# A change to a kernel

A Trainium2 kernel in raw Bass. Each change is traced through the code before it is run; then its result is given, and at the end why.

## The inputs

From the reference program:

~~~python
D_MODEL = 1024
BATCH = 1
SEQ = 1024
DEPTH = 1
PLE_DIM = 256
HG_WIDTH = D_MODEL // 2
HG_KDIM = 128
HG_HEADS = HG_WIDTH // HG_KDIM
HG_VDIM = HG_WIDTH // HG_HEADS
HG_CHUNK = 64
FOX_WIDTH = D_MODEL // 2
FOX_HDIM = 64
FOX_HEADS = FOX_WIDTH // FOX_HDIM
FOX_BLOCK = 128
D_FF = 4 * D_MODEL
N_IN = 4 * HG_WIDTH + 3 * FOX_WIDTH + FOX_HEADS + 2 * D_MODEL
LN_EPS = 1e-5
RMS_EPS = 1e-6
DEEPNORM_ALPHA = (2.0 * DEPTH) ** 0.25
DEEPNORM_BETA = (8.0 * DEPTH) ** -0.25
kernel_name = "hybrid_hgrn2_fox_deepnorm_block"
_drawn_inputs = setup_inputs
def setup_inputs(seed: int = 0) -> dict:
    key = jax.random.key(seed)
    ks = jax.random.split(key, 20)
    f32 = jnp.float32
    nrm = lambda k, shape, s: jax.random.normal(k, shape, f32) * s
    beta = DEEPNORM_BETA
    return {
        "x": nrm(ks[0], (BATCH, SEQ, D_MODEL), 1.0),
        "p": nrm(ks[1], (DEPTH, BATCH, SEQ, PLE_DIM), 1.0),
        "ln0_g": 1.0 + nrm(ks[2], (D_MODEL,), 0.02),
        "ln0_b": nrm(ks[3], (D_MODEL,), 0.02),
        "w_in": nrm(ks[4], (DEPTH, D_MODEL, N_IN), D_MODEL ** -0.5),
        "hg_lb": nrm(ks[5], (DEPTH + 1, HG_WIDTH), 1.0),
        "hg_norm_g": 1.0 + nrm(ks[6], (DEPTH, HG_WIDTH), 0.02),
        "fox_fb": jnp.linspace(1.0, 4.0, FOX_HEADS, dtype=f32)[None, :] + nrm(ks[7], (DEPTH, FOX_HEADS), 0.1),
        "w_a": nrm(ks[8], (DEPTH, HG_WIDTH, D_MODEL), beta * HG_WIDTH ** -0.5),
        "w_b": nrm(ks[9], (DEPTH, FOX_WIDTH, D_MODEL), beta * FOX_WIDTH ** -0.5),
        "w_o": nrm(ks[10], (DEPTH, D_MODEL, D_MODEL), beta * D_MODEL ** -0.5),
        "ln1_g": 1.0 + nrm(ks[11], (DEPTH, D_MODEL), 0.02),
        "ln1_b": nrm(ks[12], (DEPTH, D_MODEL), 0.02),
        "w_ff1": nrm(ks[13], (DEPTH, D_MODEL, D_FF), beta * D_MODEL ** -0.5),
        "w_ff2": nrm(ks[14], (DEPTH, D_FF, D_MODEL), beta * D_FF ** -0.5),
        "w_pg": nrm(ks[15], (DEPTH, D_MODEL, D_MODEL), D_MODEL ** -0.5),
        "w_p": nrm(ks[16], (DEPTH, PLE_DIM, D_MODEL), beta * PLE_DIM ** -0.5),
        "ln2_g": 1.0 + nrm(ks[17], (DEPTH, D_MODEL), 0.02),
        "ln2_b": nrm(ks[18], (DEPTH, D_MODEL), 0.02),
    }
def setup_inputs(seed=0):
    import zlib
    import numpy as np
    out = dict(_drawn_inputs(seed))
    spreads = {}
    factors = {'ln0_g': 2.819,
     'ln0_b': 2.917,
     'hg_lb': 6.58,
     'hg_norm_g': 30.343,
     'ln1_g': 7.846,
     'ln1_b': 8.111,
     'ln2_g': 23.703,
     'ln2_b': 23.957,
     'fox_fb': 2.685,
     'w_pg': 3.901}
    for name, (base, spread) in spreads.items():
        noise = np.random.default_rng([zlib.crc32(name.encode()), seed]).standard_normal(out[name].shape)
        drawn = base * np.exp(spread * noise) if base else spread * noise
        out[name] = __import__('jax').numpy.asarray(drawn.astype(out[name].dtype))
    for name, factor in factors.items():
        out[name] = (out[name] * factor).astype(out[name].dtype)
    return out
~~~

## The kernel

This version passes the check below. Parts that the changes do not touch are left out, as marked.

~~~python
from contextlib import ExitStack
import numpy as np
import concourse.bass as bass
from concourse import mybir
F32 = mybir.dt.float32
F32R = mybir.dt.float32r
BF16 = mybir.dt.bfloat16
U8 = mybir.dt.uint8
ALU = mybir.AluOpType
ACT = mybir.ActivationFunctionType
P = 128
S = 1024
D = 1024
KD = D // P
TT = S // P
HALF = 512
# ... lines 17 to 30 left out
C_HQ, C_HF, C_HI, C_HGATE = 0, 512, 1024, 1536
# ... lines 32 to 76 left out
WHI, WLO = 3, 7
XHI, XLO = 11, 19
PG_X, PG_G0, PG_B0 = 27, 38, 39
PG_HQ, PG_HB, PG_HK, PG_GATE = 27, 29, 31, (33, SPARE)
PG_AB, PG_S, PG_KT, PG_ST, PG_T1, PG_T2, PG_T3 = 34, 36, 37, 38, 39, 40, 41
PG_VHG, PG_YA = 42, 46
# ... lines 83 to 89 left out
PG_YAH, PG_YAL, PG_YBH, PG_YBL = (50, 51, 13, 14), (52, 53, 17, 18), (19, 20, 21, 22), (23, 24, 25, 26)
# ... lines 91 to 101 left out
SLOT = {1: 11, 2: 12, 5: 8, 6: 5, 3: 9, 7: 21, 4: 22}
PG_P1, PG_U5, PG_U2 = 25, 26, 19
PG_SQ, PG_TO = (13, 15), (17, 23)
XB, XB_LO = 43, 47
XT, XT_LO = 27, 35
XB22, XB22_LO = 52, 6
PG_ACC = [4, 52, 10, 53, 20, 6, 51, 7]
FW_SLOT = [(0, 1), (2, 3), (11, 12), (8, 5), (9, 21), (22, 19)]
PG_RS = 31
# ... lines 111 to 126 left out
for _c in range(len(CHUNKS)):
    PARTS[_c] = BESIDE.get(_c, (WHI + _c % 4, WLO + _c % 4))
# ... lines 129 to 180 left out
def block_kernel(nc, x, p, ln0_g, ln0_b, w_in, hg_lb, hg_norm_g, fox_fb, w_a, w_b, w_o, ln1_g, ln1_b,
                 w_ff1, w_ff2, w_pg, w_p, ln2_g, ln2_b, c_ident, c_causal, c_masks,
                 h_scratch, c_scratch, pw_scratch, acc_scratch, act_scratch, out):
    with ExitStack() as ctx:
        sb = lambda name, shape, dt: ctx.enter_context(nc.sbuf_tensor(name, shape, dt))
        sem = lambda name: ctx.enter_context(nc.semaphore(name))
        def view(name, dt, runs, stack):
            found, page = {}, 0
            while page < NPAGES:
                n = runs.get(page, 1)
                t = stack.enter_context(nc.sbuf_tensor(f"{name}{page}", [P, n * 1024], dt))
                for i in range(n):
                    found[page + i] = (t, i * 1024)
                page += n
            return found
        with ExitStack() as plain:
            f32_pages = view("page", F32, {0: 11, 11: 8, 19: 8, 27: 8, 35: 8, 43: 8, 51: 3}, plain)
        f32r_pages = view("parts", F32R, {0: 3, WHI: 8, XHI: 8, XLO: 8, XT: 8, XT_LO: 8, XB: 8, 51: 3}, ctx)
        def F(page, off=0, n=1024):
            t, at = f32_pages[page + off // 1024]
            return t[:, at + off % 1024:at + off % 1024 + n]
        def R(page, off=0, n=1024):
            t, at = f32r_pages[page]
            return t[:, at + off:at + off + n]
        ident = sb("ident", [P, P], F32)
        ones = sb("ones", [P, P], F32)
# ... lines 207 to 226 left out
        dense = [ctx.enter_context(nc.psum_tensor(f"dense{i}", [P, 2 * HALF], F32)) for i in range(2)]
        mixA = ctx.enter_context(nc.psum_tensor("mixA", [P, 2 * HALF], F32))
        mixB = ctx.enter_context(nc.psum_tensor("mixB", [P, 2 * HALF], F32))
        bankM = [mixA[:, 0:HALF], mixA[:, HALF:], mixB[:, 0:HALF], mixB[:, HALF:]]
        banks = [t[:, i * HALF:(i + 1) * HALF] for t in (*dense, mixA, mixB) for i in range(2)]
        ident_in, consts_in, rows_in, cols_in = sem("ident_in"), sem("consts_in"), sem("rows_in"), sem("cols_in")
        const_set, lb_mx, lb_exp, lb_ready = sem("const_set"), sem("lb_mx"), sem("lb_exp"), sem("lb_ready")
        x_in = [sem(f"x_in{t}") for t in range(TT)]
        w_landed = [sem(f"w_landed{i}") for i in range(2)]
        w0_landed = [sem(f"w0_landed{i}") for i in range(4)]
        w0_hi, w0_split = sem("w0_hi"), sem("w0_split")
        w_hi, w_hi_act, w_split = sem("w_hi"), sem("w_hi_act"), sem("w_split")
        mm_done = sem("mm_done")
        dve_step, act_step = sem("dve_step"), sem("act_step")
        var_ready, rs_est = sem("var_ready"), sem("rs_est")
        h_ready, h_turned, h_hi, h_split = sem("h_ready"), sem("h_turned"), sem("h_hi"), sem("h_split")
# ... lines 243 to 255 left out
        c_lin, c_abs, c_log, c_ready, c_stored = (
            sem("c_lin"), sem("c_abs"), sem("c_log"), sem("c_ready"), sem("c_stored"))
# ... lines 258 to 279 left out
        prod_done, cp_done, cd_done = sem("prod_done"), sem("cp_done"), sem("cd_done")
        sig_ready, acc_ready = sem("sig_ready"), sem("acc_ready")
        acc_stored = [sem(f"acc_stored{i}") for i in range(NPG)]
        sq_ready, to_ready = sem("sq_ready"), sem("to_ready")
        act_stored = [sem(f"act_stored{i}") for i in range(2)]
        f_sum, f_hi, f_split, fx_hi, fx_split, fx0_split = (
            sem("f_sum"), sem("f_hi"), sem("f_split"), sem("fx_hi"), sem("fx_split"), sem("fx0_split"))
        f_done, f_out = sem("f_done"), sem("f_out")
        fin_turned, ln2_scale, ln2_z, ln2_zg, fin_pool, fin_dve = (
            sem("fin_turned"), sem("ln2_scale"), sem("ln2_z"), sem("ln2_zg"), sem("fin_pool"), sem("fin_dve"))
        fw_in, acc_in, AFTER_X = x_in[0:6], x_in[6:8], 16
        early_in, fr_in, AFTER_W0, AFTER_EARLY = w0_landed, w0_landed, 32, 64
        fx_in, AFTER_NEGC = negc_in, 64
        rows2_in, AFTER_ROWS = rows_in, 32
        out_stored, AFTER_PW = pw_stored + pw_in, 64
# ... lines 295 to 300 stand in the diff
            JOB[name] = len(FREED)
            SET.append((1 - SET[-1] if SET else 0) if on is None else on)
            BANK.append(0)
            earlier = [j for j in range(len(FREED)) if SET[j] == SET[-1]]
            BEFORE.append(earlier[-1] if earlier else None)
            for c in range(chunk - 3, chunk + 1) if name[0] in ("vhg", "vfx") else (chunk,):
                USED_BY[c] = len(FREED)
            FREED.append(freed)
            CHUNK_OF.append(chunk)
        for t in range(TT):
            job(("vhg", t), C_VHG + 3, (v_ready, t + 1))
        job(("f", 0), 4, (f_exp, 1))
        job(("q", 0), 5, (q_ready, 1))
        for n in range(NHG):
            c = 6 + 3 * n
# ... lines 316 to 339 left out
        def out_of(*name):
            return dense[SET[JOB[name]]]
        def o_bank(G):
            return dense[1][:, (G % 2) * HALF:(G % 2) * HALF + 2 * P]
        def done(eng, *name):
            eng.wait_ge(mm_done, JOB[name] + 1)
        kview = lambda w: w.rearrange("a (k p) n -> p (a k) n", p=P)
        w_views = {"in": kview(w_in), "o": kview(w_o), "pg": kview(w_pg), "p": kview(w_p),
                   "ff1": kview(w_ff1), "ff2": kview(w_ff2), "a": kview(w_a), "b": kview(w_b)}
        ff2_rows = w_ff2.rearrange("a (j k p) n -> p k (a j) n", k=2, p=P)
        x_t = x.rearrange("a (t p) d -> (a t) p d", p=P)
        out_t = out.rearrange("a (t p) d -> (a t) p d", p=P)
        def qk_rows(e):
            return slice(64 * e, 64 * e + 64), slice(64 - 64 * e, 128 - 64 * e)
        def v_part(t, lo, view_):
            v = view_(PG_VS[t]).rearrange("q (n c f) -> q n c f", n=NPAIR, c=4)
            return v[:, :, 1:3, :] if lo else v[:, :, 0::3, :]
        def pt_part(G, lo, at=0, to=None):
            i = G % 8
            v = R(PG_PTL2 if lo else PG_PTH2, 0, 2048).rearrange("q (j n) -> q j n", n=2 * P)
            return v[:, at:i + 1 if to is None else to, (i % 2) * P:(i % 2) * P + P]
        def vtile(page, t):
            return F(page + t // 2, (t % 2) * HG, HG)
# ... lines 363 to 368 stand in the diff
            return v.rearrange("q (k n) -> q k n", k=n)
        x_raw = tiles(F(PG_XRAW, 0, KD * 1024), 8)
        b_hi, b_lo = tiles(R(XB, 0, 4096), 8), tiles(R(XB_LO, 0, 4096), 8)
        tr_all = tiles(F(XT_LO, 0, 8192), 16)
        t_hi_all, t_lo_all = tiles(R(XT, 0, 8192), 16), tiles(R(XT_LO, 0, 8192), 16)
        b22_hi_all, b22_lo_all = tiles(R(XB22, 0, 2048), 4), tiles(R(XB22_LO, 0, 2048), 4)
        def x_part(i, k, lo):
            page = {1: XB, 2: XB + 2, 3: XB22, 5: XT, 6: XT + 2, 7: XT + 4, 4: XT + 6}[i]
            if lo:
                page = {XB22: XB22_LO}.get(page, page + (XB_LO - XB if page >= XB else XT_LO - XT))
            return R(page + k // 2, (k % 2) * HALF, HALF)
        def rw_block(q, m, k):
            return F(PG_RW[q % 2], 0, 2048).rearrange("q (k n) -> q k n", k=8)[:, 4 * k - 4:4 * k, P * m - P:P * m]
        def slot_half(q, i, lo, view_=None):
# ... lines 383 to 385 left out
        def half(page, n):
            return F(page + n // 2, (n % 2) * HALF, HALF)
# ... lines 388 to 399 left out
        def _(sp):
            def load_chunk(c):
# ... lines 402 to 408 left out
                page, landed = (PG_W0 + c, w0_landed[c]) if c < 4 else (raw_page(c), w_landed[c % 2])
                k4 = [F(page, 0, HALF), F(page, HALF, HALF)]
                if kind == "ab":
                    src = [w_views["a"][:, 0:4, at:at + P], w_views["b"][:, 0:4, at:at + P]]
                elif kind == "p":
                    src = [w_views["p"][:, k, at:at + HALF] for k in range(2)]
                elif c < 4:
                    src = [w_views[kind][:, 2 * c + i, C_HI:C_HI + HALF] for i in range(2)]
                else:
                    src = [w_views[kind][:, 4 * i:4 * i + 4, at:at + P] for i in range(2)]
                for dst, s in zip(k4, src):
                    if len(s.shape) == 3:
                        dst = dst.rearrange("q (k n) -> q k n", k=s.shape[1])
                    sp.dma_start(dst, s).then_inc(landed, 16)
            def load_negc(hh):
# ... lines 424 to 430 stand in the diff
                    for t in range(4, TT):
                        sp.dma_start(F(PG_X + t), x_t[t]).then_inc(x_in[t], 16)
                if c == 5:
                    sp.dma_start(F(PG_T3, 0, P), c_causal).then_inc(consts_in, 16)
                    sp.dma_start(F(PG_T2, 0, LEVELS * P), c_masks.rearrange("q a n -> q (a n)")).then_inc(consts_in, 16)
                    with nc.allow_non_contiguous_dma(reason="a few hundred words, once"):
                        for i in range(2):
                            sp.dma_start(lbl[:, i, :], hg_lb[i].rearrange("(h q) -> q h", q=P)).then_inc(cols_in, 16)
                        sp.dma_start(ng[:, :], hg_norm_g[0].rearrange("(h q) -> q h", q=P)).then_inc(cols_in, 16)
                        sp.dma_start(fb[0:NFX, :], fox_fb.rearrange("a h -> h a")).then_inc(cols_in, 16)
                if c == 25:
                    sp.wait_ge(c_ready, 1)
                    sp.dma_start(c_scratch[:, :], F(PG_CROW)[0:NFX, :]).then_inc(c_stored, 16)
                    sp.wait_ge(c_stored, 16)
# ... lines 445 to 448 left out
                if c == C_O + 4:
# ... lines 450 to 452 left out
                    sp.dma_start(F(PG_G1), row(ln1_g[0, :])).then_inc(rows1_in, 16)
                    sp.dma_start(F(PG_B1), row(ln1_b[0, :])).then_inc(rows1_in, 16)
# ... lines 455 to 562 left out
            for w in range(6, len(FW)):
                if w == 24:
                    for i in range(2):
                        sp.wait_ge(act_stored[i], 32 * 8)
                    sp.dma_start(F(PG_G2), row(ln2_g[0, :])).then_inc(rows2_in, 16)
                    sp.dma_start(F(PG_B2), row(ln2_b[0, :])).then_inc(rows2_in, 16)
# ... lines 569 to 589 left out
        def _(pool):
            def split_head(hh, done_):
# ... lines 592 to 596 left out
                if hh == 0:
                    pool.wait_ge(mm_done, JOB["crow",] + 1)
# ... lines 599 to 609 left out
            for j in range(4):
                pool.wait_ge(w0_hi, j + 1)
                for at in (0, HALF):
                    ins = nc.gpsimd.tensor_tensor(R(WLO + j, at, HALF), F(PG_W0 + j, at, HALF),
                                                  R(WHI + j, at, HALF).bitcast(F32), ALU.subtract)
                ins.then_inc(w0_split, 1)
            for c in range(4, C_END):
# ... lines 617 to 624 left out
                elif LAST_IN[c] is not None:
# ... lines 626 to 731 left out
        def _(pe):
            mm = nc.tensor.matmul
            def three_pass(out2, whi, wlo, xhi2, xlo2, first, last):
                for o, x_ in zip(out2, xhi2):
                    mm(o, whi, x_, start=first, stop=False)
                for o, x_ in zip(out2, xlo2):
                    mm(o, whi, x_, start=False, stop=False)
                for o, x_ in zip(out2, xhi2):
                    ins = mm(o, wlo, x_, start=False, stop=last)
                return ins
            def one_pass(n, out2, whi, wlo, xhi2, xlo2, first, last):
                for o, x_ in zip(out2, xlo2 if n == 1 else xhi2):
                    ins = mm(o, wlo if n == 2 else whi, x_, start=first and n == 0, stop=last and n == 2)
                return ins
            def begin(j):
                if CHUNK_OF[j] >= 4:
                    pe.wait_ge(w_split, CHUNK_OF[j] - 3)
                if BEFORE[j] is not None:
                    pe.wait_ge(*FREED[BEFORE[j]])
            def end(ins, j):
                ins.then_inc(mm_done, 1)
            def halves(ap):
                return [ap[:, 0:HALF], ap[:, HALF:2 * HALF]]
            def feature_job(name, col, stride, acts_hi, acts_lo, ready=None, cut=halves, thirds=False):
                j = JOB[name]
                begin(j)
                hi, lo = PARTS[CHUNK_OF[j]]
                if hi == lo:
                    for k in range(KD):
                        xs = halves(acts_hi[k]) + halves(acts_lo[k])
                        for n, (o, x_) in enumerate(zip(2 * halves(dense[SET[j]][:, :]), xs)):
                            ins = mm(o, R(hi, k * P, P), x_, start=k == 0 and n < 2, stop=k == KD - 1 and n >= 2)
                        if k == KD - 1:
                            end(ins, j)
# ... lines 766 to 768 left out
                out2 = [o[:, 0:xs[0].shape[-1]] for o in halves(dense[SET[j]][:, :])[BANK[j]:][:len(xs)]]
                K = len(acts_hi)
                for k in range(K):
                    if ready is not None:
# ... lines 773 to 781 left out
                        ins = three_pass(out2, *parts)
                    if k == K - 1:
                        end(ins, j)
                    yield
            h_hi_p = [R(XHI + k) for k in range(KD)]
            h_lo_p = [R(XLO + k) for k in range(KD)]
            def value_job(name, t, between=None):
                j = JOB[name, t]
                begin(j)
                wide = lambda base, k: R(base, 0, 4096).rearrange(
                    "q (s n) -> q s n", s=4)[:, :, k * P:(k + 1) * P]
                out1 = dense[SET[j]][:, 0:HALF]
                if name == "vfx":
                    out1 = out1.rearrange("q (s n) -> q s n", s=4)
                else:
# ... lines 797 to 814 stand in the diff
                dst = (mixA, mixB)[t % 2]
                pe.wait_ge(h_ready, t + 1)
                if t >= 2:
                    pe.wait_ge(h_split, t - 1)
                for k in range(KD):
# ... lines 820 to 826 stand in the diff
                for _ in std(name):
                    pass
            def hg_step(n, i):
                par = n % 2
                if i < 2:
                    pe.wait_ge(kd_ready, n + 1)
                    if n:
                        pe.wait_ge(rs_ready, 2 * (n - 1) + i + 1)
                    for c in range(4 * i, 4 * i + 4):
                        ins = nc.tensor.transpose(bankM[i][:, (c % 4) * P:(c % 4 + 1) * P],
                                                  F(PG_T2, c * P, P), ident[:, :])
                    ins.then_inc(kt_turned, 1)
                elif i < 2 + HL:
                    hl = i - 2
                    lv, hf = hl // 2, hl % 2
# ... lines 842 to 846 left out
                    for c in range(4):
                        if lv < LEVELS - 1:
# ... lines 849 to 852 left out
                            ins = mm(o, both, late, start=True, stop=True)
                        else:
                            at = hf * HALF + c * P
                            ins = mm(bankM[hf][:, c * P:(c + 1) * P], F(PG_HK + par, at, P), F(PG_HQ + par, at, P),
                                     start=True, stop=True)
                    ins.then_inc(lvl_done, 1)
                elif i < 4 + HL:
# ... lines 860 to 863 left out
                    for c in range(4 * u, min(4 * u + 4, TT - 1)):
                        ins = mm(bankM[u][:, (c % 4) * P:(c % 4 + 1) * P], F(PG_KT, c * P, P),
                                 vtile(PG_VHG, c)[:, n * P:(n + 1) * P], start=True, stop=True)
                    ins.then_inc(upd_done, 1)
                elif i < 6 + HL:
# ... lines 869 to 872 left out
                    for c in range(4 * hf, 4 * hf + 4):
                        o = bankM[2 + hf][:, (c % 4) * P:(c % 4 + 1) * P]
                        ins = mm(o, vtile(PG_VHG, c)[:, n * P:(n + 1) * P], F(PG_S, c * P, P),
                                 start=True, stop=c == 0)
                        if c:
                            ins = mm(o, F(PG_ST, c * P, P), F(PG_T1, c * P, P), start=False, stop=True)
                    ins.then_inc(o_done, 1)
                else:
                    hf = i - 6 - HL
                    pe.wait_ge(sq_done, 2 * n + hf + 1)
                    mm(bankM[hf], mean_w[:, :], F(PG_T3, hf * HALF, HALF), start=True,
# ... lines 884 to 900 left out
            def scores(G):
# ... lines 902 to 913 left out
                for at in range(0, L, HALF):
                    cols = slice(at, max(at + 2 * P, min(L, at + HALF)))
                    last = L <= at + HALF
                    mm(mixA[:, cols], R(PG_QS[e], i * P, P), R(PG_KS[e])[:, cols], start=True, stop=False)
                    mm(mixA[:, cols], R(PG_QS[e], i * P, P), R(PG_KL[e])[:, cols], start=False, stop=not last)
                mm(mixA[:, L - P:L], identb[:, :], causal[:, :], start=False, stop=True,
                   ).then_inc(qk_done, 1)
            def turn_probs(G):
                i = G % 8
                pe.wait_ge(p_scaled, NHG + G + 1)
                for at, to in turn_pieces(G):
                    if G:
                        pe.wait_ge(pt_split, TURNED[G] - (to <= 4 and len(turn_pieces(G - 1)) == 2))
                    for j in range(at, to):
                        ins = nc.tensor.transpose(mixB[:, j * P:(j + 1) * P], F(score_page(G), j * P, P), ident[:, :])
                    ins.then_inc(p_turned, 1)
            def weigh_values(m):
# ... lines 931 to 936 left out
                for j in range(last + 1):
                    v = R(PG_VS[j], hh * P, P)
                    mm(o_bank(m), v, R(PG_PTH2 + j // 4, (j % 4) * 2 * P, 2 * P), start=j == 0, stop=False)
                    ins = mm(o_bank(m), v, R(PG_PTL2 + j // 4, (j % 4) * 2 * P, 2 * P), start=False, stop=j == last)
# ... lines 941 to 962 left out
            def turn_embeddings():
                pe.wait_ge(pe_in, 16)
                pe.wait_ge(pt_split, TURNED[16 * NPAIR])
                for k in range(2):
                    for t in range(TT):
                        ins = nc.tensor.transpose((mixA, mixB)[k][:, t * P:(t + 1) * P],
# ... lines 969 to 979 left out
            def turn_h1(t):
# ... lines 981 to 989 left out
                for k in range(KD):
                    ins = nc.tensor.transpose(mixB[:, k * P:(k + 1) * P], F(PG_R[t % 3], k * P, P), ident[:, :])
# ... lines 992 to 1010 left out
            def seven(o, page, i):
                for k in range(4):
                    hi, lo = R(page, k * P, P), R(page, HALF + k * P, P)
                    mm(o, hi, x_part(i, k, False), start=k == 0, stop=False)
                    mm(o, hi, x_part(i, k, True), start=False, stop=False)
                    ins = mm(o, lo, x_part(i, k, False), start=False, stop=k == 3)
# ... lines 1017 to 1064 left out
            def down(w, cols):
# ... lines 1066 to 1075 left out
                for j in range(8):
# ... lines 1077 to 1085 left out
                    mm(o[:, cols], hi, xh, start=j == 0, stop=False)
                    mm(o[:, cols], hi, xl, start=False, stop=False)
                    ins = mm(o[:, cols], lo, xh, start=False, stop=j == 7)
                ins.then_inc(f_done, 1)
            def turn_result(r):
# ... lines 1091 to 1095 left out
                t = RESULT[r]
                for k in range(KD):
                    ins = nc.tensor.transpose(dense[r % 2][:, k * P:(k + 1) * P], F(PG_ACC[k], t * P, P), ident[:, :])
                ins.then_inc(fin_turned, 1)
            for w in range(LAST4):
                down(w, slice(0, HALF))
            for half_ in range(2):
                for d in range(4):
                    down(LAST4 + d, slice(half_ * 256, half_ * 256 + 256))
                    turns = {(0, 0): (0,), (0, 1): (1,), (0, 2): (2,), (0, 3): (3,), (1, 0): (4,), (1, 2): (5,),
                             (1, 3): (6, 7)}.get((half_, d), ())
                    for r in turns:
                        turn_result(r)
        @block.scalar
        def _(act):
# ... lines 1111 to 1118 stand in the diff
            act.wait_ge(const_set, 4)
            def own_step(ins):
                count[0] += 1
                ins.then_inc(act_step, 1)
                act.wait_ge(act_step, count[0])
            def rstd_estimate(tile):
                i = tile % 2
                act.wait_ge(var_ready, tile + 1)
                own_step(A(rstd[:, i, 0:1], mv[:, i, 1:2], ACT.Ln, bias=eps[:, 0:1]))
                A(rstd[:, i, 0:1], rstd[:, i, 0:1], ACT.Exp, scale=-0.5).then_inc(rs_est, 1)
            x_hi_all = R(XHI, 0, KD * 1024).rearrange("q (k n) -> q k n", k=KD)
            def store_values(page, name, t, count):
                done(act, name, t)
                nc.scalar.copy(vtile(page, t), out_of(name, t)[:, 0:HG]).then_inc(v_ready, 1)
            def tokens_high(t):
                act.wait_ge(h_turned, t + 1)
# ... lines 1135 to 1144 stand in the diff
            for t in range(1, TT + 1):
                if t + 1 < TT:
                    rstd_estimate(t + 1)
                if t < TT:
                    tokens_high(t)
                store_values(PG_VHG, "vhg", t - 1, 0)
            def neg_exp(page, sem_, *name):
                done(act, *name)
                A(F(page), out_of(*name)[:, :], ACT.Exp, scale=-1.0).then_inc(sem_, 1)
            def sig_exp(page, *name):
                done(act, *name)
                own_step(A(F(page), out_of(*name)[:, :], ACT.Exp, scale=-1.0))
            def sig_log(page):
                own_step(A(F(page), F(page), ACT.Ln, bias=1.0))
            def sig_end(page, sem_):
                A(F(page), F(page), ACT.Exp, scale=-1.0).then_inc(sem_, 1)
            def sigmoid(page, sem_, *name):
                done(act, *name)
                A(F(page), out_of(*name)[:, :], ACT.Sigmoid).then_inc(sem_, 1)
# ... lines 1164 to 1175 left out
            def scaled_copy(page, sem_, scale, *name):
                done(act, *name)
                nc.scalar.mul(F(page), out_of(*name)[:, :], scale).then_inc(sem_, 1)
# ... lines 1179 to 1199 left out
            for n in range(NHG):
                nxt = n + 1
                q_page, b_page = PG_HQ + nxt % 2, PG_HB + nxt % 2
                for hl in range(HL):
                    if n == 0 or hl >= 2:
                        level_exp(n, hl)
                    if hl < 2:
                        act.wait_ge(kt_turned, 2 * n + hl + 1)
                        nc.scalar.copy(F(PG_KT, hl * HALF, HALF), bankM[hl]).then_inc(kt_done, 1)
# ... lines 1209 to 1253 left out
            def head_high(hh, k):
                n, e = hh // 2, hh % 2
                own, other = qk_rows(e)
                act.wait_ge(fq_ready, n + 1)
                act.wait_ge(fk_ready, n + 1)
                if hh >= 2:
                    act.wait_ge(qk_done, 8 * (hh - 1))
                raw = F(PG_FK)[own, :] if k else F(PG_FQ[n % 2])[own, :]
                dst = R(PG_QS[e])[own, :] if k == 0 else R(PG_KS[e])[own if k == 1 else other, :]
                nc.scalar.copy(dst, raw).then_inc(qk_hi, 1)
            for k in range(3):
                head_high(0, k)
            tmp = F(PG_XP)[0:NFX, :]
            done(act, "crow")
            nc.scalar.copy(tmp, out_of("crow")[LOW_AT:LOW_AT + NFX, :]).then_inc(c_low, 1)
# ... lines 1269 to 1275 stand in the diff
                    act.wait_ge(c_stored, 16)
                nc.scalar.copy(v_part(t, False, R), out_of("vfx", t)[:, 0:HG].rearrange(
                    "q (n c f) -> q n c f", n=NPAIR, c=2)).then_inc(v_ready, 1)
                if t < 3:
                    head_high(1, t)
            def stream_out(k):
                if k >= 5:
                    act.wait_ge(qk_lo, NHG + 2 * (6 if k == 5 else 8))
                    if k == 7:
                        act.wait_ge(qk_done, 8 * 7)
                    neg_exp(G_PAGES[k - 5], gx_exp, "gx", k - 5)
                elif k % 2 == 0:
                    n = k // 2 + 1
                    act.wait_ge(qk_lo, NHG + 4 * n)
# ... lines 1290 to 1300 left out
            def high_parts(G):
# ... lines 1302 to 1304 left out
                for p, (at, to) in enumerate(turn_pieces(g)):
                    act.wait_ge(p_turned, TURNED[g] + p + 1)
                    nc.scalar.copy(pt_part(g, False, at, to), mixB[:, at * P:to * P].rearrange(
                        "q (j n) -> q j n", n=P)).then_inc(pt_done, 1)
            for G in range(16 * NPAIR + 4):
# ... lines 1310 to 1324 left out
                if G >= 4 and G % 2 == 0:
# ... lines 1326 to 1328 left out
                    nc.scalar.copy(F(PG_YB[m // 8], (m % 4) * 2 * P, 2 * P)[own, :], o_bank(m)[other, :]).then_inc(o_moved, 1)
# ... lines 1330 to 1336 left out
            for k in range(4):
                if k == 2:
                    done(act, "gx", 15)
                nc.scalar.copy(R(PG_YAH[k]), F(PG_YA + k)).then_inc(y_hi, 1)
            sigmoid(G_PAGES[15], gx_exp, "gx", 15)
            act.wait_ge(o_ready, 8 * NPAIR)
            for k in range(4):
                nc.scalar.copy(R(PG_YBH[k]), F(PG_YB[k])).then_inc(y_hi, 1)
            for m in range(KD - 1):
                act.wait_ge(m_sum, m + 1)
                nc.scalar.copy(R(PG_GA[m]), F(PG_M1 + 2 * (m % 2))).then_inc(y_hi, 1)
            for hf in range(2):
                act.wait_ge(m_sum, KD + hf)
                nc.scalar.copy(R(PG_GA[KD - 1], hf * HALF, HALF),
                               F(PG_M1 + 2 * ((KD - 1) % 2), hf * HALF, HALF)).then_inc(y_hi, 1)
            nc.scalar.preload_act_table_set("natural_log_exp_and_others")
            def pe_parts():
                for k in range(2):
                    act.wait_ge(pe_turned, k + 1)
                    nc.scalar.copy(R(PG_PTH + k), (mixA, mixB)[k][:, :]).then_inc(pe_hi, 1)
            def h1_high(t):
                cols = slice(t * P, (t + 1) * P)
                mixed = mixB[:, :].rearrange("q (k n) -> q k n", k=KD)
# ... lines 1360 to 1362 left out
                nc.scalar.copy(x_raw[:, :, cols], mixed).then_inc(h1_raw, 1)
                if t < 4:
                    nc.scalar.copy(b_hi[:, :, cols], mixed).then_inc(h1_hi, 1)
                else:
                    act.wait_ge(h1_raw, t + 1)
                    nc.scalar.copy(b22_hi_all[:, :, (t - 4) * P:(t - 3) * P], x_raw[:, 4:8, cols]).then_inc(b22_hi, 1)
            def t_high(t):
# ... lines 1370 to 1372 left out
                nc.scalar.copy(t_hi_all[:, :, tt], tr_all[:, :, tt]).then_inc(t_hi, 1)
            for h in range(2):
                for m in range(KD):
                    done(act, "mix", h, m)
                    nc.scalar.copy(F(PG_MIX + m, h * HALF, HALF),
                                   out_of("mix", h, m)[:, 0:HALF]).then_inc(mix_ready, 1)
                    c = C_O + 8 * h + m + 4
                    if c in HI_BY_ACT:
                        act.wait_ge(w_landed[c % 2], 32 * (c // 2 - 1))
                        nc.scalar.copy(R(PARTS[c][0]), F(RAW + c % 2)).then_inc(w_hi_act, 1)
# ... lines 1383 to 1397 left out
            def early_high(e, i):
# ... lines 1399 to 1403 left out
                nc.scalar.copy(R(EARLY_SLOT[e][i - 1], 0, HALF), F(EARLY_RAW[e], (i - 1) * HALF, HALF)).then_inc(s_hi, 1)
            def early_take(e, i):
# ... lines 1406 to 1409 left out
                nc.scalar.copy(half(PG_P1E if i == 1 else PG_C11E, e), banks[n % 4]).then_inc(early_out, 1)
            def weight_high(q, i):
                if i in SUMS:
                    act.wait_ge(s_sum, SUM_N[q, i])
                    src = as4(F(SLOT[i], HALF, HALF))
                else:
# ... lines 1416 to 1422 left out
                    src = rw_block(q, *{1: (1, 1), 2: (1, 2), 4: (2, 2)}[i])
                nc.scalar.copy(as4(slot_half(q, i, False)), src).then_inc(s_hi, 1)
# ... lines 1425 to 1453 left out
            def last_high(t, n):
# ... lines 1455 to 1461 left out
                nc.scalar.copy(t_hi_all[:, k, cols], tr_all[:, k, cols]).then_inc(t_hi, 1)
# ... lines 1463 to 1488 left out
            def fx_high(pr, g):
                act.wait_ge(fx_in[pr % 2], AFTER_NEGC + 64 * (pr // 2 + 1))
                nc.scalar.copy(R(FX_HI[pr % 2] + g), F(FX_LO[pr % 2] + g)).then_inc(fx_hi, 1)
            def fw_high(w):
                h, i, d = FW[w]
                if i in SUMS:
                    act.wait_ge(f_sum, FSUM_N[w])
                    src = F(PG_RS + d)
                else:
                    act.wait_ge(fw_in[w % 6], AFTER_X + 16 * (w // 6 + 1))
                    src = F(FW_SLOT[w % 6][1])
                nc.scalar.copy(R(FW_SLOT[w % 6][0]), src).then_inc(f_hi, 1)
            last = NPAIRS - 1
            highs = [e for e in SEQ if HI_STEP[e] >= 0]
            for n, (q, i) in enumerate(SEQ):
                if i == 1:
                    act.wait_ge(prod_done, DONE[q, i])
                    act.wait_ge(cd_done, CD_N[q - 2 if q >= NPG + 2 else 1, 6])
                    nc.scalar.copy(half(PG_P1, q % 2), banks[(n + 4) % 8]).then_inc(cp_done, 1)
# ... lines 1508 to 1550 left out
            for r in range(TT):
# ... lines 1552 to 1554 left out
                act.wait_ge(ln2_scale, BY_ACT.index(r) + 1)
                if r >= 4:
                    act.wait_ge(out_stored[r % 4], AFTER_PW + 16)
                A(F(PG_OUT + r % 4), dense[r % 2][:, :], ACT.Identity, scale=rstd[:, r % 2, 2:3],
                  bias=rstd[:, r % 2, 1:2]).then_inc(ln2_z, 1)
        @block.vector
        def _(dve):
            V = nc.vector
            count = [0]
            def then(ins):
                count[0] += 1
                ins.then_inc(dve_step, 1)
                dve.wait_ge(dve_step, count[0])
            V.memset(ones[:, :], 1.0).then_inc(const_set, 1)
# ... lines 1569 to 1576 stand in the diff
                return V.tensor_scalar(rstd[:, i, 3:4], mv[:, i, 1:2], LN_EPS, -0.5, ALU.add, ALU.mult)
            def newton(i):
                est, work, res, hv = (rstd[:, i, j:j + 1] for j in range(4))
                then(V.tensor_scalar(work, est, est, hv, ALU.mult, ALU.mult))
                then(V.tensor_scalar(res, work, 1.5, est, ALU.add, ALU.mult))
            def norm_begin(dst, src, i, g, tile):
                dve.wait_ge(var_ready, tile + 1)
                half_var(i)
                then(V.scalar_tensor_tensor(out=dst, in0=src, scalar=mv[:, i, 0:1], in1=g,
                                            op0=ALU.subtract, op1=ALU.mult))
            def norm_end(dst, i, b, tile):
                dve.wait_ge(rs_est, tile + 1)
                newton(i)
                return V.scalar_tensor_tensor(out=dst, in0=dst, scalar=rstd[:, i, 2:3], in1=b,
                                              op0=ALU.mult, op1=ALU.add)
            def norm_apply(dst, src, i, g, b, tile):
                norm_begin(dst, src, i, g, tile)
                return norm_end(dst, i, b, tile)
            def low_part(lo_all, hi_all, src, t):
                cols = slice(t * P, (t + 1) * P)
                return V.tensor_tensor(lo_all[:, :, cols], src[:, :].rearrange("q (k n) -> q k n", k=KD),
                                       hi_all[:, :, cols].bitcast(F32), ALU.subtract)
# ... lines 1599 to 1614 stand in the diff
            for t in range(1, TT):
                if t + 1 < TT:
                    tokens_stats(t + 1)
                    tokens_norm(t + 1)
# ... lines 1619 to 1625 stand in the diff
            for c in range(4):
                V.tensor_copy(masks[:, 0:LEVELS - 1, 64 * c:64 * c + 64], F(PG_T2, 0, LEVELS * P).rearrange("q (a n) -> q a n", n=P)[:, 0:LEVELS - 1, 0:64])
                ins = V.tensor_copy(masks[:, LEVELS - 1, c * P:(c + 1) * P], F(PG_T2, (LEVELS - 1) * P, P))
            then(ins)
            then(V.memset(F(PG_S), 0.0))
            dve.wait_ge(cols_in, 64)
            then(V.tensor_tensor(lbt[:, 2, :], lbl[:, 0, :], lbl[:, 1, :], ALU.max))
            V.tensor_tensor(lbt[:, 0, :], lbl[:, 0, :], lbt[:, 2, :], ALU.subtract)
            V.tensor_tensor(lbt[:, 1, :], lbl[:, 1, :], lbt[:, 2, :], ALU.subtract).then_inc(lb_mx, 1)
            dve.wait_ge(lb_exp, 1)
            then(V.tensor_tensor(lbt[:, 0, :], lbt[:, 2, :], lbt[:, 3, :], ALU.add))
            then(V.reciprocal(lbt[:, 1, :], lbt[:, 0, :]))
            then(V.tensor_tensor(lb[:, :], lbt[:, 2, :], lbt[:, 1, :], ALU.mult))
            then(V.tensor_scalar(omlb[:, :], lb[:, :], -1.0, 1.0, ALU.mult, ALU.add))
            def q_part(n):
# ... lines 1641 to 1649 left out
            def decay_part(n):
                b = F(PG_HB + n % 2)
                dve.wait_ge(f_log, n + 1)
                for c in range(TT):
                    ins = V.tensor_tensor_scan(b[:, c * P:(c + 1) * P], ones[:, :], b[:, c * P:(c + 1) * P],
# ... lines 1655 to 1769 left out
                    gate_part(n + 1)
                head_out(n, 1)
            z, tmp = F(PG_CROW)[0:NFX, :], F(PG_XP)[0:NFX, :]
            done(dve, "crow")
            dve.wait_ge(c_low, AFTER_LB + 1)
            V.scalar_tensor_tensor(out=z, in0=out_of("crow")[0:NFX, :], scalar=fb[0:NFX, :], in1=tmp,
                                   op0=ALU.add, op1=ALU.add).then_inc(c_lin, 1)
            dve.wait_ge(c_lin, 1)
            V.scalar_tensor_tensor(out=tmp, in0=z, scalar=-1.0, in1=z, op0=ALU.mult, op1=ALU.max).then_inc(c_abs, 1)
            dve.wait_ge(w_split, C_VFX)
            for t in range(TT):
                if t in (3, 5):
                    e = (3, 5).index(t)
                    V.memset(R(PG_KL[e])[qk_rows(e)[1], :].bitcast(F32), 0.0)
                dve.wait_ge(v_ready, TT + t + 1)
# ... lines 1785 to 1791 stand in the diff
                    V.tensor_scalar(z, tmp, -1.0, None, ALU.mult).then_inc(c_ready, 1)
            blocks = R(PG_PTH2, 0, 6 * 1024).rearrange("q (j n) -> q j n", n=2 * P)
            for G in range(16 * NPAIR + 4):
                if 1 <= G < 65:
                    g = G - 1
                    dve.wait_ge(p_ready, g + 1)
                    if g >= 2:
                        dve.wait_ge(p_scaled, NHG + g - 1)
                    V.reciprocal(rinv[:, g % 2, :], psm[:, g % 4, :]).then_inc(rinv_ready, 1)
                if G < 64:
                    hh, L = G // 8, (G % 8 + 1) * P
                    dve.wait_ge(qk_done, G + 1)
                    if G % 8 == 0:
                        dve.wait_ge(negc_in[hh % 2], 16 * (hh // 2 + 1))
# ... lines 1806 to 1817 left out
                if 2 <= G < 66:
# ... lines 1819 to 1824 left out
                    for p, (at, to) in enumerate(turn_pieces(g)):
                        dve.wait_ge(pt_done, TURNED[g] + p + 1)
                        V.tensor_tensor(pt_part(g, True, at, to), mixB[:, at * P:to * P].rearrange("q (j n) -> q j n", n=P),
                                        pt_part(g, False, at, to).bitcast(F32), ALU.subtract).then_inc(pt_split, 1)
# ... lines 1829 to 1839 left out
            for k in range(8):
                dve.wait_ge(y_hi, k + 1)
                src, hi, lo = ((F(PG_YA + k), PG_YAH[k], PG_YAL[k]) if k < 4
                               else (F(PG_YB[k - 4]), PG_YBH[k - 4], PG_YBL[k - 4]))
                V.tensor_tensor(R(lo), src, R(hi).bitcast(F32), ALU.subtract).then_inc(y_split, 1)
# ... lines 1845 to 1877 left out
            for k in range(2):
                dve.wait_ge(pe_hi, k + 1)
                V.tensor_tensor(R(PG_PTL + k), (mixA, mixB)[k][:, :], R(PG_PTH + k).bitcast(F32),
                                ALU.subtract).then_inc(pe_split, 1)
            def h1_low(t):
                mixed = mixB[:, :].rearrange("q (k n) -> q k n", k=KD)
# ... lines 1884 to 1886 left out
            def token_sums(t):
                mixed = mixB[:, :].rearrange("q (k n) -> q k n", k=KD)
# ... lines 1889 to 1929 left out
            for t in range(TT + 1):
# ... lines 1931 to 1933 left out
                if t < TT:
# ... lines 1935 to 1940 left out
                    norm_stats(r, t % 2)
# ... lines 1942 to 2062 left out
            def result_stats(r):
# ... lines 2064 to 2068 left out
                norm_stats(dense[r % 2][:, :], r % 2)
# ... lines 2070 to 2079 left out
            def centre_tile(r):
                i = r % 2
                dve.wait_ge(var_ready, 2 * TT + r + 1)
                then(V.scalar_tensor_tensor(out=dense[i][:, :], in0=dense[i][:, :], scalar=mv[:, i, 0:1], in1=F(PG_G2),
                                            op0=ALU.subtract, op1=ALU.mult))
            def finish_tile(r):
# ... lines 2086 to 2089 left out
                V.scalar_tensor_tensor(out=F(PG_OUT + r % 4), in0=dense[i][:, :], scalar=rstd[:, i, 2:3], in1=F(PG_B2),
# ... lines 2091 to 2153 left out
_INS = ["x", "p", "ln0_g", "ln0_b", "w_in", "hg_lb", "hg_norm_g", "fox_fb", "w_a", "w_b", "w_o", "ln1_g", "ln1_b",
# ... lines 2155 to 2187 left out
~~~

## The check

Each version is built for the chip and then run in the instruction-level simulator with its race detector on. The run must end, and the outputs must be finite and agree with the reference within bounds. A version can fail by a data race, a semaphore race, a deadlock, NaN or inf, wrong values, a read of memory that it has not written, or a refusal by the build. The simulator fills memory that was never written with NaN and refuses most reads of bytes that still belong to an earlier tile.

## Change 1, to the kernel above

~~~diff
--- before.py
+++ after.py
@@ -295,6 +295,7 @@
         qk_hi, qk_lo, v_split, p_scaled = kd_sub, kd_exp, eb_exp, qe_ready
         k_hi = sem("k_hi")
         c_low, AFTER_LB = lb_exp, 1
+        row_spread, row_kept, AFTER_SPREAD = c_abs, c_log, 2
         heads_high = lambda hh: NHG + (3 * hh + 3 if hh < 2 else hh + 5)
         JOB, FREED, CHUNK_OF, USED_BY, SET, BANK, BEFORE = {}, [], [], {}, [], [], []
         def job(name, chunk, freed, on=None):
@@ -363,6 +364,8 @@
         def level_views(page, off, m):
             v = F(page, off, HALF).rearrange("q (a n) -> q a n", n=2 * m)
             return v[:, :, 0:m], v[:, :, m:2 * m], v[:, :, m - 1:m]
+        def one_row(vec):
+            return vec.rearrange("(a n) -> a n", a=1)
         def row(vec):
             return vec.partition_broadcast(P)
         def tiles(v, n):
@@ -424,7 +427,7 @@
                 if hh >= 2:
                     sp.wait_ge(x_ready, 8 * (hh - 1))
                 sp.dma_start(F(PG_NEGC[hh % 2]), row(c_scratch[hh, :])).then_inc(negc_in[hh % 2], 16)
-            sp.dma_start(F(PG_X), x_t[0]).then_inc(x_in[0], 16)
+            sp.dma_start(F(PG_X, 0, HALF), x_t[0][:, 0:HALF]).then_inc(x_in[0], 16)
             for c in range(C_END):
                 load_chunk(c)
                 if c == 3:
@@ -797,18 +800,38 @@
                     wide = lambda base, k: R(base + k // 2, (k % 2) * HALF, HALF)
                 for k in range(KD):
                     xh, xl = R(XHI + k, t * P, P), R(XLO + k, t * P, P)
-                    if (name, t, k % 2) == ("vhg", 0, 0):
-                        pe.wait_ge(w0_split, k // 2 + 1)
                     mm(out1, xh, wide(WHI, k), start=k == 0, stop=False)
                     mm(out1, xh, wide(WLO, k), start=False, stop=False)
                     ins = mm(out1, xl, wide(WHI, k), start=False, stop=k == KD - 1)
                     if between and between[0] == k:
                         between[1](t + 1)
                 end(ins, j)
+            def first_values():
+                j = JOB["vhg", 0]
+                begin(j)
+                out1 = dense[SET[j]][:, 0:HALF]
+                weight = lambda base, k: R(base + k // 2, (k % 2) * HALF, HALF)
+                for k in range(KD):
+                    if k % 2 == 0:
+                        pe.wait_ge(w0_hi, k // 2 + 1)
+                    mm(out1, R(XHI + k, 0, P), weight(WHI, k), start=k == 0, stop=False)
+                    mm(out1, R(XLO + k, 0, P), weight(WHI, k), start=False, stop=False)
+                for k in range(KD):
+                    if k % 2 == 0:
+                        pe.wait_ge(w0_split, k // 2 + 1)
+                    ins = mm(out1, R(XHI + k, 0, P), weight(WLO, k), start=False, stop=k == KD - 1)
+                    if k == 3:
+                        turn_tokens(1)
+                end(ins, j)
             def std(name):
                 return feature_job(name, 0, P, h_hi_p, h_lo_p)
-            pe.wait_ge(ident_in, 16)
             pe.wait_ge(const_set, 2)
+            pe.wait_ge(rows_in, 32)
+            for page, to in ((PG_G0, mixB), (PG_B0, dense[1])):
+                for at in (0, HALF):
+                    ins = mm(to[:, at:at + HALF], ones[0:1, :], F(page, at, HALF)[0:1, :], start=True, stop=True)
+                ins.then_inc(row_spread, 1)
+            pe.wait_ge(ident_in, 32)
             def turn_tokens(t):
                 if t == TT:
                     return
@@ -820,7 +843,10 @@
                     ins = nc.tensor.transpose(dst[:, k * P:(k + 1) * P], F(PG_X + t, k * P, P), ident[:, :])
                 ins.then_inc(h_turned, 1)
             turn_tokens(0)
-            for t in range(TT):
+            pe.wait_ge(row_kept, 2)
+            pe.wait_ge(h_split, 1)
+            first_values()
+            for t in range(1, TT):
                 pe.wait_ge(h_split, t + 1)
                 value_job("vhg", t, (2, turn_tokens))
             for name in (("f", 0), ("q", 0)):
@@ -1111,8 +1137,9 @@
             A = nc.scalar.activation
             count = [0]
             nc.scalar.preload_act_table_set("natural_log_exp_and_others")
-            act.dma_start(F(PG_G0), row(ln0_g)).then_inc(rows_in, 16)
-            act.dma_start(F(PG_B0), row(ln0_b)).then_inc(rows_in, 16)
+            act.dma_start(F(PG_G0)[0:1, :], one_row(ln0_g)).then_inc(rows_in, 16)
+            act.dma_start(F(PG_B0)[0:1, :], one_row(ln0_b)).then_inc(rows_in, 16)
+            act.dma_start(F(PG_X, HALF, HALF), x_t[0][:, HALF:]).then_inc(ident_in, 16)
             act.dma_start(ident[:, :], c_ident).then_inc(ident_in, 16)
             for t in range(1, 4):
                 act.dma_start(F(PG_X + t), x_t[t]).then_inc(x_in[t], 16)
@@ -1135,10 +1162,15 @@
                 nc.scalar.copy(x_hi_all[:, :, t * P:(t + 1) * P],
                                (mixA, mixB)[t % 2][:, :].rearrange("q (k n) -> q k n", k=KD)).then_inc(h_hi, 1)
                 act.dma_start(h_scratch[t], F(PG_X + t)).then_inc(h_stored[t % 2], 16)
+            def keep_row(n):
+                act.wait_ge(row_spread, n + 1)
+                nc.scalar.copy(F((PG_G0, PG_B0)[n]), (mixB, dense[1])[n][:, :]).then_inc(row_kept, 1)
             rstd_estimate(0)
             for j in range(4):
                 act.wait_ge(w0_landed[j], 32)
                 nc.scalar.copy(R(WHI + j), F(PG_W0 + j)).then_inc(w0_hi, 1)
+                if j < 2:
+                    keep_row(j)
                 if j == 1:
                     tokens_high(0)
                     rstd_estimate(1)
@@ -1269,7 +1301,7 @@
             for t in range(TT):
                 done(act, "vfx", t)
                 if t == 1:
-                    act.wait_ge(c_abs, 1)
+                    act.wait_ge(c_abs, AFTER_SPREAD + 1)
                     own_step(A(tmp, tmp, ACT.Exp, scale=-1.0))
                     A(tmp, tmp, ACT.Ln, bias=1.0).then_inc(c_log, 1)
                 if t == TT - 1:
@@ -1569,8 +1601,10 @@
             V.memset(mean_w[:, :], 1.0 / P).then_inc(const_set, 1)
             V.memset(eps[:, 0:1], LN_EPS).then_inc(const_set, 1)
             V.memset(eps[:, 1:2], RMS_EPS).then_inc(const_set, 1)
-            def norm_stats(src, i):
+            def norm_stats(src, i, second=None):
                 V.bn_stats(stats[:, i, 0, :], src[:, 0:HALF])
+                if second is not None:
+                    dve.wait_ge(*second)
                 then(V.bn_stats(stats[:, i, 1, :], src[:, HALF:]))
                 V.bn_aggr(mv[:, i, :], stats[:, i, :, :]).then_inc(var_ready, 1)
             def half_var(i):
@@ -1599,16 +1633,19 @@
             all8 = lambda page: R(page, 0, KD * 1024).rearrange("q (k n) -> q k n", k=KD)
             def tokens_stats(t):
                 dve.wait_ge(x_in[t], 16)
-                norm_stats(F(PG_X + t), t % 2)
+                norm_stats(F(PG_X + t), t % 2, (ident_in, 32) if t == 0 else None)
             def tokens_norm(t):
                 norm_apply(F(PG_X + t), F(PG_X + t), t % 2, F(PG_G0), F(PG_B0), t).then_inc(h_ready, 1)
             def tokens_low(t):
                 dve.wait_ge(h_hi, t + 1)
                 low_part(all8(XLO), all8(XHI), (mixA, mixB)[t % 2], t).then_inc(h_split, 1)
             tokens_stats(0)
-            dve.wait_ge(rows_in, 32)
-            tokens_norm(0)
+            dve.wait_ge(row_spread, 1)
+            norm_begin(F(PG_X), F(PG_X), 0, mixB[:, :], 0)
+            dve.wait_ge(row_spread, 2)
+            norm_end(F(PG_X), 0, dense[1][:, :], 0).then_inc(h_ready, 1)
             tokens_stats(1)
+            dve.wait_ge(row_kept, 2)
             norm_begin(F(PG_X + 1), F(PG_X + 1), 1, F(PG_G0), 1)
             tokens_low(0)
             norm_end(F(PG_X + 1), 1, F(PG_B0), 1).then_inc(h_ready, 1)
@@ -1619,7 +1656,6 @@
                 tokens_low(t)
             for i in range(2):
                 dve.wait_ge(h_stored[i], 16 * (TT // 2))
-            dve.wait_ge(ident_in, 16)
             dve.wait_ge(consts_in, 32)
             V.tensor_copy(identb[:, :], ident[:, :])
             V.tensor_copy(causal[:, :], F(PG_T3, 0, P))
@@ -1785,7 +1821,7 @@
                 V.tensor_tensor(v_part(t, True, R), out_of("vfx", t)[:, 0:HG].rearrange("q (n c f) -> q n c f", n=NPAIR, c=2),
                                 v_part(t, False, R).bitcast(F32), ALU.subtract).then_inc(v_split, 1)
                 if t == 1:
-                    dve.wait_ge(c_log, 1)
+                    dve.wait_ge(c_log, AFTER_SPREAD + 1)
                     then(V.scalar_tensor_tensor(out=z, in0=z, scalar=0.0, in1=tmp, op0=ALU.min, op1=ALU.subtract))
                     then(V.memset(tmp, 1.0))
                     then(V.tensor_tensor_scan(tmp, tmp, z, 0.0, ALU.mult, ALU.add))
~~~

### Trace

1. Hunks in order.
   - Setup: `row_spread, row_kept` become names for `c_abs, c_log`, with offset 2. `one_row` is a [1, 1024] view.
   - SP: `x_t[0]` loads only columns 0..511 on `x_in[0]`.
   - PE: the `w0_split` wait leaves `value_job`. `first_values` is new. Four K=1 matmuls write mixB and dense[1]. The `ident_in` wait becomes 32. The loop over `vhg` starts at 1.
   - ACT: `ln0_g` and `ln0_b` load into one partition each. The second half of x tile 0 loads on `ident_in`. `keep_row` copies mixB and dense[1] to pages 38 and 39. The `c_abs` wait becomes 3.
   - DVE: `norm_stats` gains a middle wait. Tile 0 takes gamma and beta from PSUM. `row_kept` 2 is awaited. A wait on `ident_in` is removed. The `c_log` wait becomes 3.

2. Setup names. Could old and new increments satisfy each other's waits? On `c_abs`, PE adds 2 at the start. DVE adds the third at the `crow` work, after its own `dve.wait_ge(row_spread, 2)` and long after `keep_row`'s waits of 1 and 2 (reaching `crow` needs the PE, which waited for `row_kept` 2). On `c_log`, ACT adds 1, 1, then the `ACT.Ln` increment. PE and DVE wait for 2 first; DVE then waits for 3. ACT waits for DVE's third `c_abs` increment before its third `c_log`, and DVE has passed wait 2 by then. The printed later waits are both shifted. Any use in omitted lines cannot be examined.

3. x tile 0 in two DMAs. `x_in[0]` still receives 16, so `AFTER_X = 16` and the wait `16 + 16 * ...` remain right. `ident_in` receives 16 + 16 from two DMAs in flight. An intermediate 16 would prove neither, but every printed wait asks for 32, which is the full total.
   DVE reads 0:HALF after `x_in[0]` ≥ 16, waits for `(ident_in, 32)`, then reads HALF:. `norm_begin` reads all 1024 columns after both. The removed DVE wait before `identb` is covered by that earlier 32.

4. Row loads. Page 38 partition 0 and page 39 partition 0 hold 1024 floats each. `rows_in` totals 32 and PE waits for 32. `AFTER_ROWS = 32` is therefore unchanged. Only partition 0 is written; does anyone read partitions 1..127 before they are filled? PE uses `[0:1, :]`. DVE's first read of `F(PG_G0)` is tile 1, after `row_kept` ≥ 2, and ACT's copies fill all 128 partitions.

5. Spreading matmuls. `ones[0:1, :]` is [1,128] fp32, rhs [1,512] fp32, output [128,512] fp32: one bank each. K=1 and N=512 are legal, and both operands start at partition 0. Is `ones` written? `const_set` ≥ 2 covers the memsets of `ones` and `mean_w`, in DVE order. The product 1·g with one term gives the gamma row on all partitions. `start=True` clears each bank's bits, so nothing accumulates. PE writes complete in order, so the increment on the second matmul covers both halves.

6. `keep_row` overwrites partition 0 of the pages that PE reads. `act.wait_ge(row_spread, n + 1)` holds it until those matmuls finish, and they waited for the DMAs.

7. DVE tile 0. `norm_begin(..., mixB[:, :], 0)` has in0 in SBUF and in1 in PSUM: one PSUM tensor input, which is allowed. Its output is SBUF. `norm_end` is likewise with dense[1]. Arithmetic is (x − mean)·g, then ·rstd + b, unchanged.

8. PSUM sharing between ACT and DVE. After `row_spread` ≥ 1, ACT copies mixB and DVE reads mixB; after 2, both may read dense[1]. What separates the two reads? Nothing printed: ACT is gated by `w0_landed[0]`, DVE by `var_ready` 1. The PSUM page of the Trainium skill says that reads by ScalarE and VectorE of one bank and quadrant in the same cycle collide on silicon. That is a real chip hazard. For data ordering both are reads, with no writer between them, so their values are independent of order. Whether this check's detector flags two reads is not stated; the printed lines leave it as a risk.

9. Reuse of those banks by writers. `turn_tokens(0)` writes mixA. `turn_tokens(1)` writes mixB: PE has passed `row_kept` ≥ 2 (ACT reads done) and `h_ready` ≥ 1 for tile 0 (DVE's reads done). `("vhg", 0)` is set 0, dense[0]; `("vhg", 1)` is set 1, dense[1], with `BEFORE` None, yet `row_kept` 2 and `h_ready` 1 precede it on PE. Both old readers are closed.

10. `first_values`. First pass, k = 0..7: waits `w0_hi` 1,2,3,4 at k = 0,2,4,6, terms hi·hi and lo·hi. Second pass: waits `w0_split` 1..4, term hi·lo. The first matmul starts, k = 7 stops: 24 matmuls, the same three terms. Weight k is page WHI + k//2 at offset 0 or 512, matching the load `2 * c + i`. X parts are ready through `h_split` ≥ 1, which follows `h_hi`. `turn_tokens(1)` at k = 3 writes mixB, another bank, so dense[0]'s open sum survives. `end` increments `mm_done` once.

11. Removed `w0_split` wait: later `vhg` jobs follow PE's wait for 4 in program order.

12. Cycle check. PE spreads need only `const_set` and `rows_in`. DVE stats 0 need x and ident; the estimate comes from ACT's `rstd_estimate(0)`, issued before `keep_row`. Then `h_ready` 1 lets PE transpose. ACT at j = 1 performs `keep_row(1)` before `tokens_high(0)`, which needs `h_turned` 1. DVE's `row_kept` 2 is thus met before its `tokens_low(0)`. ACT's `rstd_estimate(1)` needs `var_ready` 2 from `tokens_stats(1)`, issued before the `row_kept` wait. PE's pass 1 needs `w0_hi` 3 and 4, from j = 2,3 afterwards. The mid-job `turn_tokens(1)` needs `h_ready` 2: DVE has `rs_est` 2 by then, and `tokens_low(0)` needs only `h_hi` 1. No cycle appears.

13. For t = 1, `value_job` calls `turn_tokens(2)` into mixA, waiting `h_split` ≥ 1: tile 0's reader is done. The last trip gives t + 1 = 8, which returns at once.

14. Weighing. Counts, first writers, bank reuse and order all close on printed lines. The riskiest new access is the pair of unordered ACT and DVE reads of mixB and dense[1]: a collision on silicon, but no data conflict, and later overwrites are held by `pe.wait_ge(row_kept, 2)` and the `h_ready` wait. The forecast is a pass, with a data-race report on the bank as the main alternative.

Verdict before the run: it passes the check (chance of passing: 66 in 100).

### Result

The version failed with a data race.

~~~text
PsumBankConflict: PSUM bank conflict (core 0): DVE READ(mixB) and the earlier Activation READ(mixB) both use PSUM bank 6, partitions 0-31, and nothing orders them: the earlier instruction is Activation instruction #11 and engine DVE is only synchronized with Activation instructions through #0.
Prior Instruction I-10793 : ACT TensorCopy wait:S[c_abs]>=1 out=[dt.float32@page35_set+3072:[[8192, 128], [1, 1024]]] in=[dt.float32@mixB_set:[[1024, 128], [1, 1024]]]  update:S[c_log]++1
Current Instruction I-13080 : DVE TensorScalarPtr out=[dt.float32@page27_set:[[8192, 128], [1, 1024]]] in=[dt.float32@page27_set:[[8192, 128], [1, 1024]], dt.float32@mv_set:[[4, 128], [1, 1]], dt.float32@mixB_set:[[1024, 128], [1, 1024]]] op0=AluOpType.subtract reverse0=False op1=AluOpType.mult reverse1=False apply_transpose=False is_tensor_scalar_addr=False is_scalar_tensor_tensor=True is_tensor_tensor_scan=False negate_second_output=False  update:S[dve_step]++1
~~~

## Trying a fix

Step 8 found this: `keep_row(0)` is the Activation READ(mixB), the tile 0 `norm_begin` the DVE READ(mixB), unordered on bank 6. The dense[1] pair has the same gap. Making ACT wait for `h_ready` 1 orders both pairs and keeps tile 0's direct PSUM reads.

~~~diff
--- before.py
+++ after.py
@@ -1165,4 +1165,5 @@
             def keep_row(n):
                 act.wait_ge(row_spread, n + 1)
+                act.wait_ge(h_ready, 1)
                 nc.scalar.copy(F((PG_G0, PG_B0)[n]), (mixB, dense[1])[n][:, :]).then_inc(row_kept, 1)
             rstd_estimate(0)
~~~

The first `h_ready` increment follows both DVE reads, so neither ACT copy can overlap them. Tile 0 needs only `rs_est` 1, issued before the loop, so no cycle forms. The second `h_ready` increment follows DVE's wait for `row_kept` 2, hence both new waits, so the count is safe. The remaining risk is another use of `c_abs` or `c_log` in left-out lines, or a fault hidden until now; a pass is likely. Chance of passing: 86 in 100.

The patched version passed the check.

The run confirms that one `act.wait_ge(h_ready, 1)` closes the `mixB` conflict and the `dense[1]` pair; it was not run on a chip. The patch cures the fault, but `keep_row(0)` now waits for `norm_end` too, holding back ACT's copies for `w0_hi` 2 to 4. "Tile 0 needs only `rs_est` 1" is false: it also waits for `x_in[0]` 16, `(ident_in, 32)` and `row_spread` 2. None of these needs ACT work behind the new wait, so the conclusion that no cycle forms holds.

## Why change 1 failed

The Trainium skill's PSUM page decides it: two different engines on one bank and quadrant must be ordered, reads against reads included. A wait that both readers share on their producer orders neither against the other. Before the change, gamma and beta came to SBUF by DMA, and the readers of a transposed tile were ordered by `h_hi`. The page measures `PSUM_COLLISION`, status 1004 and mostly wrong read data for such overlapping reads.

The trace in hindsight. Step 8 went wrong only in its weighing. It found the exact pair, asked what separates the reads, answered "Nothing printed", and cited the collision rule. It then fell back on "For data ordering both are reads, with no writer between them", and step 14 repeated "no data conflict". Step 14's "order all close on printed lines" is false: step 8 had found two reads that no printed line orders. The forecast leaned on a check that looks only for a writer, although step 8 left that open as a risk. The report shows that the check also refuses an unordered read against a read.

The printed code sufficed: `act.wait_ge(row_spread, n + 1)` in `keep_row` and `dve.wait_ge(row_spread, 1)` before `norm_begin` share one producer. The lines that step 14 named, `pe.wait_ge(row_kept, 2)` and the `h_ready` wait, close only the later PE overwrites, as step 9 rightly found.

Step 8 also named `dense[1]` as a second unordered pair. The message reports only `mixB`.

To carry over. When a change lets two of TensorE, ScalarE and VectorE access one PSUM bank in the same 32-partition quadrant, look for a wait, or a chain of waits, that orders one access after the other, even when both only read; a shared wait on the producer does not.
